# Earlier start of the attention score pipeline inside the last QKV projection group, with earlier query and key transposes

A Trainium2 kernel in Tile, reviewed for correctness before it was run.

## The reference

~~~python
import math
import jax, jax.numpy as jnp
from jax import lax
import numpy as np
D_MODEL = 1024
BATCH = 1
SEQ = 256
DEPTH = 2
DEC_BATCH = 1
DEC_SEQ = 1024
PAST_LEN = 128
N_MIXERS = 2
N_ATTN_LAYERS = (DEPTH + 1) // 2
N_CONV_LAYERS = DEPTH // 2
HEAD_DIM = 64
N_HEADS = D_MODEL // HEAD_DIM
N_KV_HEADS = 4
GROUP = N_HEADS // N_KV_HEADS
Q_DIM = N_HEADS * HEAD_DIM
KV_DIM = N_KV_HEADS * HEAD_DIM
QKV_DIM = Q_DIM + 2 * KV_DIM
Q_BLOCK = 128
GRID_W = 64
ROPE_AXIS_DIM = HEAD_DIM // 2
ROPE_THETA = 10000.0
CONV_WIDTH = 31
CONV_PAD = CONV_WIDTH // 2
FFN_DIM = ((8 * D_MODEL + 3 * 256 - 1) // (3 * 256)) * 256
RMS_EPS = 1e-6
LN_EPS = 1e-5
kernel_name = "hybrid_axial_gqa_conformer_encoder"
def _rms_norm(x, g):
    xf = x.astype(jnp.float32)
    y = xf * lax.rsqrt(jnp.mean(xf * xf, axis=-1, keepdims=True) + RMS_EPS)
    return (y * g.astype(jnp.float32)).astype(x.dtype)
def _layer_norm(x, g, b):
    xf = x.astype(jnp.float32)
    mu = jnp.mean(xf, axis=-1, keepdims=True)
    xc = xf - mu
    var = jnp.mean(xc * xc, axis=-1, keepdims=True)
    y = xc * lax.rsqrt(var + LN_EPS)
    return (y * g.astype(jnp.float32) + b.astype(jnp.float32)).astype(x.dtype)
def _axial_rope_tables(seq_len):
    rows = seq_len // GRID_W
    row_ids = jnp.repeat(jnp.arange(rows, dtype=jnp.float32), GRID_W)
    col_ids = jnp.tile(jnp.arange(GRID_W, dtype=jnp.float32), rows)
    inv_freq = ROPE_THETA ** (-jnp.arange(0, ROPE_AXIS_DIM, 2, dtype=jnp.float32) / ROPE_AXIS_DIM)
    ang_r = row_ids[:, None] * inv_freq[None, :]
    ang_c = col_ids[:, None] * inv_freq[None, :]
    return jnp.cos(ang_r), jnp.sin(ang_r), jnp.cos(ang_c), jnp.sin(ang_c)
def _rotate_half(x, cos, sin):
    f = x.shape[-1] // 2
    x1, x2 = x[..., :f], x[..., f:]
    c = cos[:, None, :]
    s = sin[:, None, :]
    return jnp.concatenate([x1 * c - x2 * s, x2 * c + x1 * s], axis=-1)
def _apply_axial_rope(x, tables):
    cos_r, sin_r, cos_c, sin_c = tables
    xf = x.astype(jnp.float32)
    xr = _rotate_half(xf[..., :ROPE_AXIS_DIM], cos_r, sin_r)
    xc = _rotate_half(xf[..., ROPE_AXIS_DIM:], cos_c, sin_c)
    return jnp.concatenate([xr, xc], axis=-1).astype(x.dtype)
def _attention(h, w_qkv, q_norm_g, k_norm_g, w_o):
    B, S, _ = h.shape
    qkv = h @ w_qkv
    q = qkv[..., :Q_DIM].reshape(B, S, N_HEADS, HEAD_DIM)
    k = qkv[..., Q_DIM:Q_DIM + KV_DIM].reshape(B, S, N_KV_HEADS, HEAD_DIM)
    v = qkv[..., Q_DIM + KV_DIM:].reshape(B, S, N_KV_HEADS, HEAD_DIM)
    tables = _axial_rope_tables(S)
    scale = 1.0 / math.sqrt(HEAD_DIM)
    q = _apply_axial_rope(_rms_norm(q, q_norm_g), tables) * jnp.asarray(scale, dtype=h.dtype)
    k = _apply_axial_rope(_rms_norm(k, k_norm_g), tables)
    n_blk = S // Q_BLOCK
    qb = q.reshape(B, n_blk, Q_BLOCK, N_KV_HEADS, GROUP, HEAD_DIM).transpose(1, 0, 2, 3, 4, 5)
    def one_block(q_blk):
        s = jnp.einsum('bqkgd,bskd->bkgqs', q_blk, k, preferred_element_type=jnp.float32)
        p = jax.nn.softmax(s, axis=-1).astype(v.dtype)
        return jnp.einsum('bkgqs,bskd->bqkgd', p, v)
    o = lax.map(one_block, qb)
    o = o.transpose(1, 0, 2, 3, 4, 5).reshape(B, S, Q_DIM)
    return o @ w_o
def _conformer_conv(h, w_in, b_in, dw_w, dw_b, ln_g, ln_b, w_out, b_out):
    C = h.shape[-1]
    u = h @ w_in + b_in
    a, gate = u[..., :C], u[..., C:]
    u = a * jax.nn.sigmoid(gate)
    u = lax.conv_general_dilated(
        u, dw_w[:, None, :], window_strides=(1,), padding=[(CONV_PAD, CONV_PAD)],
        dimension_numbers=('NWC', 'WIO', 'NWC'), feature_group_count=C) + dw_b
    u = jax.nn.silu(_layer_norm(u, ln_g, ln_b))
    return u @ w_out + b_out
def _swiglu(h, w_gate, w_up, w_down):
    return (jax.nn.silu(h @ w_gate) * (h @ w_up)) @ w_down
def _trunk(x, attn_norm_g, w_qkv, q_norm_g, k_norm_g, w_o,
           conv_norm_g, conv_w_in, conv_b_in, dw_w, dw_b, conv_ln_g, conv_ln_b, conv_w_out, conv_b_out,
           ffn_norm_g, w_gate, w_up, w_down, final_norm_g):
    for i in range(DEPTH):
        j = i // N_MIXERS
        if i % N_MIXERS == 0:
            x = x + _attention(_rms_norm(x, attn_norm_g[j]), w_qkv[j], q_norm_g[j], k_norm_g[j], w_o[j])
        else:
            x = x + _conformer_conv(_rms_norm(x, conv_norm_g[j]), conv_w_in[j], conv_b_in[j], dw_w[j], dw_b[j],
                                    conv_ln_g[j], conv_ln_b[j], conv_w_out[j], conv_b_out[j])
        x = x + _swiglu(_rms_norm(x, ffn_norm_g[i]), w_gate[i], w_up[i], w_down[i])
    return _rms_norm(x, final_norm_g)
def setup_inputs(seed: int = 0) -> dict:
    key = jax.random.key(seed)
    ks = jax.random.split(key, 24)
    f32 = jnp.float32
    def w(k, shape, fan_in):
        return jax.random.normal(k, shape, f32) * (fan_in ** -0.5)
    def gain(k, shape):
        return 1.0 + 0.02 * jax.random.normal(k, shape, f32)
    def bias(k, shape):
        return 0.02 * jax.random.normal(k, shape, f32)
    D, F, NA, NC = D_MODEL, FFN_DIM, N_ATTN_LAYERS, N_CONV_LAYERS
    return {
        "x_prompt": jax.random.normal(ks[0], (BATCH, SEQ, D), f32),
        "x_sample": jax.random.normal(ks[1], (DEC_BATCH, DEC_SEQ, D), f32),
        "attn_norm_g": gain(ks[2], (NA, D)),
        "w_qkv": w(ks[3], (NA, D, QKV_DIM), D),
        "q_norm_g": gain(ks[4], (NA, HEAD_DIM)),
        "k_norm_g": gain(ks[5], (NA, HEAD_DIM)),
        "w_o": w(ks[6], (NA, Q_DIM, D), Q_DIM),
        "conv_norm_g": gain(ks[7], (NC, D)),
        "conv_w_in": w(ks[8], (NC, D, 2 * D), D),
        "conv_b_in": bias(ks[9], (NC, 2 * D)),
        "dw_w": w(ks[10], (NC, CONV_WIDTH, D), CONV_WIDTH),
        "dw_b": bias(ks[11], (NC, D)),
        "conv_ln_g": gain(ks[12], (NC, D)),
        "conv_ln_b": bias(ks[13], (NC, D)),
        "conv_w_out": w(ks[14], (NC, D, D), D),
        "conv_b_out": bias(ks[15], (NC, D)),
        "ffn_norm_g": gain(ks[16], (DEPTH, D)),
        "w_gate": w(ks[17], (DEPTH, D, F), D),
        "w_up": w(ks[18], (DEPTH, D, F), D),
        "w_down": w(ks[19], (DEPTH, F, D), F),
        "final_norm_g": gain(ks[20], (D,)),
    }
def reference(x_prompt, x_sample, attn_norm_g, w_qkv, q_norm_g, k_norm_g, w_o,
              conv_norm_g, conv_w_in, conv_b_in, dw_w, dw_b, conv_ln_g, conv_ln_b, conv_w_out, conv_b_out,
              ffn_norm_g, w_gate, w_up, w_down, final_norm_g):
    y_prompt = _trunk(x_prompt, attn_norm_g, w_qkv, q_norm_g, k_norm_g, w_o,
                      conv_norm_g, conv_w_in, conv_b_in, dw_w, dw_b, conv_ln_g, conv_ln_b, conv_w_out, conv_b_out,
                      ffn_norm_g, w_gate, w_up, w_down, final_norm_g)
    y_sample = _trunk(x_sample, attn_norm_g, w_qkv, q_norm_g, k_norm_g, w_o,
                      conv_norm_g, conv_w_in, conv_b_in, dw_w, dw_b, conv_ln_g, conv_ln_b, conv_w_out, conv_b_out,
                      ffn_norm_g, w_gate, w_up, w_down, final_norm_g)
    return (y_prompt, y_sample)
_first_inputs = setup_inputs
def setup_inputs(seed=0):
    import zlib
    import numpy as np
    out = dict(_first_inputs(seed))
    spreads = {}
    factors = {'attn_norm_g': 8.0,
     'q_norm_g': 8.0,
     'k_norm_g': 8.0,
     'conv_norm_g': 29.365,
     'conv_b_in': 28.198,
     'dw_b': 23.344,
     'conv_ln_g': 36.487,
     'conv_ln_b': 35.28,
     'conv_b_out': 26.228,
     'ffn_norm_g': 2.845,
     'final_norm_g': 8.729}
    for name, (base, spread) in spreads.items():
        noise = np.random.default_rng([zlib.crc32(name.encode()), seed]).standard_normal(out[name].shape)
        drawn = base * np.exp(spread * noise) if base else spread * noise
        out[name] = __import__('jax').numpy.asarray(drawn.astype(out[name].dtype))
    for name, factor in factors.items():
        out[name] = (out[name] * factor).astype(out[name].dtype)
    return out
_narrow_inputs = setup_inputs
def setup_inputs(seed=0):
    out = dict(_narrow_inputs(seed))
    wider = {'conv_ln_g': 3.42, 'conv_ln_b': 3.35, 'conv_b_out': 3.33, 'final_norm_g': 3.33}
    for name, times in wider.items():
        mean = out[name].mean()
        out[name] = (mean + times * (out[name] - mean)).astype(out[name].dtype)
    return out
_drawn_inputs = setup_inputs
def setup_inputs(seed=0):
    import zlib
    import numpy as np
    out = dict(_drawn_inputs(seed))
    spreads = {}
    factors = {}
    for name, (base, spread) in spreads.items():
        noise = np.random.default_rng([zlib.crc32(name.encode()), seed]).standard_normal(out[name].shape)
        drawn = base * np.exp(spread * noise) if base else spread * noise
        out[name] = __import__('jax').numpy.asarray(drawn.astype(out[name].dtype))
    for name, factor in factors.items():
        out[name] = (out[name] * factor).astype(out[name].dtype)
    return out
~~~

## The kernel before

This version passed the check below.

Parts that the change does not touch are left out, as marked.

~~~python
from contextlib import ExitStack
import numpy as np
import concourse.bass as bass
import concourse.tile as tile
from concourse import mybir
from concourse.masks import make_identity
from concourse._compat import with_exitstack
F32 = mybir.dt.float32
F32R = mybir.dt.float32r
I32 = mybir.dt.int32
AF = mybir.ActivationFunctionType
ALU = mybir.AluOpType
AX = mybir.AxisListType
PSUM = bass.MemoryType.PSUM
DRAM = bass.MemoryType.DRAM
P = 128
D = 1024
NK = D // P
SP, SS = 256, 1024
T = SP + SS
NT = T // P
HD = 64
FF = 2816
CW = 31
PAD = CW // 2
RMS_EPS = 1e-6
LN_EPS = 1e-5
SLOT = 688
(R_CONV, R_F0, R_F1, R_DWB, R_LNG, R_LNB, R_BOUT, R_BA, R_BG, R_DW) = range(10)
NROW = R_DW + CW
class Half:
    def __init__(self, lo, hi):
        self.lo, self.hi = lo, hi
        self.len = hi - lo
        self.n = self.len // 2
        self.per = next(k for k in (3, 4) if self.n % k == 0 and self.n // k <= P)
        self.w = self.n // self.per
        self.nst = 2 * self.per
HA, HB = Half(0, 640), Half(640, 1280)
CA, CB = Half(0, 624), Half(624, 1280)
GAP = PAD + 1
WEIGHTS, RAW, THIRDS = 5, 4, 2
FOLLOW = 2
LAG = 7
EARLY = 2
AHEAD = 2
SLOTS, SQUARES, LOADS = 48, 3, 3
RATE, RATE0 = 5, 4
WAIT = 12
PE_ACT = {mybir.EngineType.PE, mybir.EngineType.Activation}
PE_DVE = {mybir.EngineType.PE, mybir.EngineType.DVE}
@with_exitstack
def trunk(ctx: ExitStack, tc: tile.TileContext, a: dict):
    nc = tc.nc
    V, S, PE, GP = nc.vector, nc.scalar, nc.tensor, nc.gpsimd
    dram = ctx.enter_context(tc.tile_pool(name="dram", bufs=1, space=DRAM))
    q_d = [dram.tile([T, D], F32, name=f"q_d{i}") for i in range(2)]
    o_d = dram.tile([D, T], F32, name="o_d")
    x_d = dram.tile([D, T], F32, name="x_d")
    u_d, c_d = (dram.tile([P, NK, SLOT], F32, name=name) for name in ("u_d", "c_d"))
    w7_d = {(m, f): dram.tile([P, 7, D], F32, name=f"w7_{m}_{f}") for m in ("w_gate", "w_up") for f in range(0, FF // P, 2)}
    const = ctx.enter_context(tc.tile_pool(name="const", bufs=1))
    small = ctx.enter_context(tc.tile_pool(name="small", bufs=4))
    wp = ctx.enter_context(tc.tile_pool(name="wp", bufs=1))
    ident = const.tile([P, P], F32, name="ident")
    make_identity(nc, ident)
    ident_r = const.tile([P, P], F32R, name="ident_r")
    V.tensor_copy(out=ident_r, in_=ident)
    mean_m = const.tile([P, P], F32, name="mean_m")
    GP.memset(mean_m, 1.0 / D)
    ones = const.tile([P, 1], F32, name="ones")
    GP.memset(ones, 1.0)
    cols = const.tile([P, NK, NROW], F32, name="cols")
# ... lines 74 to 79 left out
    def rsqrt_steps(v, shape, scale, eps):
        rows = shape[0]
        w = small.tile([P, 8], F32, name="rs_w")[:rows, :shape[1]]
        V.tensor_scalar(out=w, in0=v, scalar1=scale, scalar2=eps, op0=ALU.mult, op1=ALU.add)
        r = small.tile([P, 8], F32, name="rs_r", bufs=5)[:rows, :shape[1]]
        yield r
        for _ in newton(w, r, *(small.tile([P, 8], dt, name=f"rs_{n}")[:rows, :shape[1]]
# ... lines 87 to 110 left out
    def weights(src, g=None, room=None):
        raw = wp.tile([P, D], F32, tag="raw", bufs=RAW, name="raw")
# ... lines 113 to 115 left out
        hl = pool.tile([P, 2, D], F32R, tag=tag, bufs=bufs, name="hl")
# ... lines 117 to 122 left out
    def seven(src1, src2, keep=None):
        q = D // 2
        def parts(raw, at_k):
            n = 2 if at_k < 6 else 1
            if n == 2:
                hl = wp.tile([P, 2, D], F32R, tag="hl", bufs=WEIGHTS, name="hl")
            else:
                hl = hp.tile([P, 2, q], F32R, tag="h3", bufs=THIRDS, name="h3")
            flat = hl.rearrange("p h c -> p (h c)").bitcast(F32)
            if src1 is None:
                nc.sync.dma_start(flat, keep.rearrange("p n c -> p (n c)")[:, at_k * D:(at_k + n) * D])
                return hl
            split(hl[:, 0, :], hl[:, 1, :], raw)
            if keep is not None:
                nc.sync.dma_start(keep.rearrange("p n c -> p (n c)")[:, at_k * D:(at_k + n) * D], flat)
            return hl
        if src1 is None:
            t1, t3, t2, t4 = (parts(None, k) for k in (0, 2, 4, 6))
        else:
            a, b = (wp.tile([P, D], F32, tag="raw", bufs=RAW, name="raw") for _ in range(2))
# ... lines 143 to 145 left out
            third = hp.tile([P, q], F32, tag="third", bufs=THIRDS, name="third")
# ... lines 147 to 158 left out
    kvp = tc.alloc_tile_pool(name="kvp", bufs=1, side="right")
    k_h = kvp.tile([P, 4, T], F32R, name="k_h")
    k_l = kvp.tile([P, 4, T], F32R, name="k_l")
    v_hl = kvp.tile([P, NT, 4, 2, HD], F32R, name="v_hl")
    r_q = [[kvp.tile([P, NT // 2, 8], F32, name=f"r_q{cg}{b}") for b in range(2)] for cg in range(2)]
# ... lines 164 to 172 left out
    def load_q(j, qt0, nq):
        if "at" in pools:
            q = pools["at"].tile([P, 4, 2, P], F32R, tag="q", bufs=3, name="q")
        else:
            first = wp.tile([P, 2, D], F32R, tag="hl", bufs=WEIGHTS, name="qs").rearrange("p h c -> p (h c)")
# ... lines 178 to 184 left out
    def turn_q(j, qt0, nq, h):
# ... lines 186 to 188 left out
        ps = pool.tile([P, 512], F32R, tag=tag, name="trq")
# ... lines 190 to 192 left out
        if q2 is None:
            q2 = pools["at"].tile([P, 512], F32R, tag=f"q2{h}", bufs=2, name=f"q2{h}")
        S.copy(out=q2[:, :w], in_=ps[:, :w].bitcast(F32))
        q2s[j, qt0, h] = q2
    class Unit:
# ... lines 198 to 207 left out
        def score(self, n, midway):
            s = pools["s"].tile([P, 1024], F32, tag="s", name="s")
            runs = [(h, i, m * self.w + c, c) for m, (h, i) in enumerate(self.tiles[n])
                    for c in range(0, self.w, 512)]
            e = min(self.w, 512)
            for r, (h, i, at_c, c) in enumerate(runs):
                if 2 * r == len(runs):
                    midway()
                for part, kk in enumerate((k_h, k_l)):
                    PE.matmul(s[:, at_c:at_c + e], q2s[self.j, self.qt0, h][:, i * P:(i + 1) * P],
                              kk[:, self.g, self.kt0 * P + c:self.kt0 * P + c + e], start=part == 0, stop=part == 1)
            self.s[n] = s
        def peak(self, n):
            nm = small.tile([P, 4], F32, name="nm")
            s = self.s[n]
            for k, (h, i) in enumerate(self.tiles[n]):
                b, i = divmod(self.qt0 + i, NT // 2)
                head = self.j % 4 * 2 + h
                c = slice(k * self.w, (k + 1) * self.w)
                V.tensor_scalar(out=s[:, c], in0=s[:, c], scalar1=r_q[self.j // 4][b][:, i, head:head + 1],
                                scalar2=None, op0=ALU.mult, op1=ALU.min, accum_out=nm[:, k:k + 1])
            self.nm[n] = nm
        def soft(self, n):
            m = len(self.tiles[n])
            s, nm = self.s.pop(n), self.nm.pop(n)
            if "at" in pools:
                p = pools["at"].tile([P, 1024], F32, tag="p", bufs=12, name="p")
            elif len(early) < RAW:
                p = wp.tile([P, D], F32, tag="raw", bufs=RAW, name="p")
                early.append(p)
            else:
                if len(early) == RAW:
                    early.append(wp.tile([P, 2, D], F32, tag="hl", bufs=WEIGHTS, name="p"))
                    p = early[-1][:, 0]
                else:
                    p = early[-1][:, 1]
                early.append(early[-1])
            l = small.tile([P, 4], F32, name="l")
            for i in range(m):
                c = slice(i * self.w, (i + 1) * self.w)
                S.activation(out=p[:, c], in_=s[:, c], func=AF.Exp, bias=nm[:, i:i + 1], scale=-1.0,
                             accum_out=l[:, i:i + 1])
            self.l[n] = (p, l)
        def scale(self, n):
            m = len(self.tiles[n])
            p, l = self.l.pop(n)
            rl = small.tile([P, 4], F32, name="rl")
            V.reciprocal(out=rl[:, :m], in_=l[:, :m])
            for i in range(m):
                c = slice(i * self.w, (i + 1) * self.w)
                GP.tensor_scalar(out=p[:, c], in0=p[:, c], scalar1=rl[:, i:i + 1], scalar2=1.0, op0=ALU.mult,
                                 op1=ALU.mult)
                self.p[n * m + i] = p[:, c]
        def turn(self, kt):
            ps = pools["t"][0].tile([P, 512], F32, tag="pt", name="pt")
            for n in range(4):
                PE.transpose(ps[:, n * P:(n + 1) * P], self.p[n][:, kt * P:(kt + 1) * P], ident)
            ph = pools["at"].tile([P, 512], F32R, tag="ph", bufs=3, name="ph")
            pl = pools["at"].tile([P, 512], F32R, tag="pl", bufs=3, name="pl")
            split(ph, pl, ps)
            self.pt[kt] = (ph, pl)
        def values(self, kt):
            if kt == 0:
                self.o = pools["o"].tile([P, 512], F32, tag="o", name="o")
            vv = v_hl[:, self.kt0 + kt, self.g].rearrange("p l d -> p (l d)")
            ph, pl = self.pt.pop(kt)
            PE.matmul(self.o, vv, ph, start=kt == 0, stop=False)
            PE.matmul(self.o, vv, pl, start=False, stop=kt == self.nk - 1)
            if kt < self.nk - 1:
                return
            os_ = pools["at"].tile([P, 512], F32, tag="os", bufs=3, name="os")
            S.copy(out=os_, in_=self.o)
            lo = pools["at"].tile([HD, 512], F32, tag="lo", bufs=2, name="lo")
            nc.sync.dma_start(lo, os_[HD:, :])
            GP.tensor_tensor(out=lo, in0=os_[:HD, :], in1=lo, op=ALU.add)
            c0, w = self.qt0 * P, self.nq * P
            if self.h is None:
                nc.sync.dma_start(o_d[self.j * P:(self.j + 1) * P, c0:c0 + w].rearrange("(h d) t -> d h t", h=2),
                                  lo.rearrange("d (h t) -> d h t", h=2))
            else:
                r0 = self.j * P + self.h * HD
                nc.sync.dma_start(o_d[r0:r0 + HD, c0:c0 + w], lo)
    us = [Unit(u) for u in units]
    steps = [(u, kt) for u in us for kt in range(u.nk)]
    tiles = [(u, n) for u in us for n in range(len(u.tiles))]
    lead = 6 + LAG
    WAT = [len(steps) - 40 - i for i in range(2)]
    loads = {}
    for k, (u, n) in enumerate(tiles):
        if n == 0 and u.h in (None, 0):
            loads.setdefault(max(2 * k - lead - 6, -lead), []).append((load_q, u))
            for h in range(2):
                at_k = 2 * k - lead - 2 + (h * 2 * len(u.tiles) if u.h is not None else h)
                loads.setdefault(max(at_k, -lead), []).append((lambda j, q, n, h=h: turn_q(j, q, n, h), u))
    def attention():
        begin = loads[-lead]
        for what, u in begin:
            if what is load_q:
                what(u.j, u.qt0, u.nq)
        loads[-lead] = [e for e in begin if e[0] is not load_q]
        yield
        past = [None, None]
        for s in range(-lead, len(steps)):
            fresh = None
            def queries():
                for what, u in loads.pop(s, ()):
                    what(u.j, u.qt0, u.nq)
            if s < 0:
                queries()
            if (s + lead) % 2 == 0 and (s + lead) // 2 < len(tiles):
                u, n = fresh = tiles[(s + lead) // 2]
                u.score(n, queries)
                u.peak(n)
            queries()
            if 0 <= s + AHEAD < len(steps):
                u, kt = steps[s + AHEAD]
                u.turn(kt)
            if past[1] is not None:
                past[1][0].soft(past[1][1])
            if past[0] is not None:
                past[0][0].scale(past[0][1])
            past = [past[1], fresh]
            if s >= 0:
                u, kt = steps[s]
                u.values(kt)
                if s >= LAG:
                    next(pools["late"], None)
                if (u.qt0, kt, u.j, u.h) == (6, 7, js[0], 1):
                    for k in range(NK):
                        if k % 3 == 0:
                            o_a.append(wp.tile([P, 3, 640], F32, tag="hl", bufs=WEIGHTS, name="o_a"))
                        nc.sync.dma_start(o_a[-1][:, k % 3, :], o_d[k * P:(k + 1) * P, HA.lo:HA.hi])
                if s in WAT:
                    c = slice(len(w_a) * P, (len(w_a) + 1) * P)
                    w_a.append(weights(a["w_o"][0][:, c].rearrange("(k p) c -> p k c", p=P)))
            yield
    attend = attention()
    qt = tc.alloc_tile_pool(name="qt", bufs=2, space=PSUM, side="right")
    with tc.tile_pool(name="qa", bufs=1) as qa, tc.tile_pool(name="qm", bufs=4, space=PSUM) as qm, \
            tc.manual_schedule(engines=PE_ACT):
        rs = {}
        def load_x(t):
            x = qa.tile([P, D], F32, tag="x", bufs=2, name="x")
            (nc.sync if t < 2 else nc.gpsimd).dma_start(x, x_rows(t))
            return x
        def room():
            return qa.tile([P, 2, NK, P], F32R, tag="hn", bufs=5, name="hn")
        def prep(t, x=None, hl=None):
            x = load_x(t) if x is None else x
            ps = qt.tile([P, NK, P], F32, tag="tr", name="tr")
            for k in range(NK):
                PE.transpose(ps[:, k, :], x[:, k * P:(k + 1) * P], ident)
            hl = room() if hl is None else hl
            split(hl[:, 0], hl[:, 1], ps)
            ss = small.tile([P, 1], F32, name="ss")
            S.activation(out=x, in_=x, func=AF.Square, accum_out=ss)
            if t >= NT // 2:
                S.copy(out=x, in_=ps.rearrange("p k t -> p (k t)"))
                nc.scalar.dma_start(x_d[:, t * P:(t + 1) * P].rearrange("(k p) t -> p k t", p=P),
                                 x.rearrange("p (k t) -> p k t", k=NK))
            r = kvp.tile([P, 2], F32, tag="r", bufs=NT, name="r")
            V.tensor_copy(out=r[:, 0:1], in_=rsqrt(ss, (P, 1), 1.0 / D, RMS_EPS))
            V.scalar_tensor_tensor(out=r[:, 1:2], in0=r[:, 0:1], scalar=1.0 / HD, in1=r[:, 0:1], op0=ALU.mult,
                                   op1=ALU.mult)
            rs[t] = r
            return hl
        x0, h0 = load_x(0), room()
        grow = qa.tile([P, 512], F32, tag="t2", bufs=1, name="grow")[:NK, :P]
        nc.scalar.dma_start(grow, a["attn_norm_g"][0].rearrange("(k p) -> k p", p=P))
        g_ps = qt.tile([P, NK], F32, tag="tr", name="g_ps")
        PE.transpose(g_ps, grow, ident[:NK, :NK])
        g_col = qa.tile([P, NK], F32, name="g_col")
        S.copy(out=g_col, in_=g_ps)
        hns = [prep(0, x0, h0)]
        seq = [(0, 2), (0, 0), (0, 1), (1, 1), (1, 2), (1, 0)]
        use = [0, 4, 8, 8, 12, 16]
        blocks = [(cg, k2) for cg in (2, 0, 1, 2, 0) for k2 in range(NK // 2)]
        got = []
        def fetch(n):
            while len(got) < min(n, len(blocks)):
                cg, k2 = blocks[len(got)]
                src = a["w_qkv"][0, k2 * 256:(k2 + 1) * 256, cg * 512:(cg + 1) * 512]
# ... lines 390 to 395 left out
        raws = qa.tile([P, 2, 8, HD], F32, tag="x", bufs=2, name="raws")
# ... lines 397 to 399 left out
        def tables(name, scale):
            g = qa.tile([P, HD], F32, name=f"g_{name}")
# ... lines 402 to 404 left out
            c = qa.tile([P, 8, HD], F32, name=f"c_{name}")
            s = qa.tile([P, 8, HD], F32, name=f"s_{name}")
# ... lines 407 to 414 left out
        def rope(ps, nh, t, tabs, ss, adder=GP):
# ... lines 416 to 418 left out
            sq = qa.tile([P, 512], F32, tag="sq", bufs=1, name="sq")[:, :w]
            S.activation(out=sq, in_=ps, func=AF.Square)
            V.tensor_reduce(out=ss, in_=sq.rearrange("p (h d) -> p h d", d=HD), axis=AX.X, op=ALU.add)
            t1 = qa.tile([P, 512], F32, tag="t1", bufs=2, name="t1")[:, :w]
            V.tensor_tensor(out=t1.rearrange("p (h d) -> p h d", d=HD), in0=ps.rearrange("p (h d) -> p h d", d=HD),
                            in1=c[:, pt:pt + 1, :].to_broadcast([P, nh, HD]), op=ALU.mult)
            t2 = qa.tile([P, 512], F32, tag="t2", bufs=1, name="t2")[:, :w]
            t24 = t2.rearrange("p (n x h f) -> p n x h f", x=2, h=2, f=16)
            p4 = ps.rearrange("p (n x h f) -> p n x h f", x=2, h=2, f=16)
            s4 = s.rearrange("p t (x h f) -> p t x h f", x=2, h=2)
            for h in range(2):
                V.tensor_tensor(out=t24[:, :, :, h, :], in0=p4[:, :, :, 1 - h, :],
                                in1=s4[:, pt:pt + 1, :, h, :].to_broadcast([P, nh, 2, 16]), op=ALU.mult)
            adder.tensor_tensor(out=t1, in0=t1, in1=t2, op=ALU.add)
            return t1.rearrange("p (h d) -> p h d", d=HD)
        qtabs = tables("q_norm_g", 0.125)
        ktabs = tables("k_norm_g", 1.0)
        def project(hl, ws):
            ps = qm.tile([P, 512], F32, tag="mm", name="mm")
            for k in range(NK):
                wh, wl = ws[k]
                PE.matmul(ps, hl[:, 0, k, :], wh, start=k == 0, stop=False)
                PE.matmul(ps, hl[:, 0, k, :], wl, start=False, stop=False)
                PE.matmul(ps, hl[:, 1, k, :], wh, start=False, stop=k == NK - 1)
            return ps
        def columns():
            rows = wp.tile([P, D], F32, tag="raw", bufs=RAW, name="rows")
            for r, (name, i) in enumerate((("conv_norm_g", 0), ("ffn_norm_g", 0), ("ffn_norm_g", 1), ("dw_b", 0),
                                           ("conv_ln_g", 0), ("conv_ln_b", 0), ("conv_b_out", 0))):
                nc.sync.dma_start(rows[r:r + 1, :], a[name][i:i + 1, :])
            nc.sync.dma_start(rows[R_BA:R_BG + 1, :], a["conv_b_in"][0].rearrange("(r c) -> r c", c=D))
            nc.sync.dma_start(rows[R_DW:NROW, :], a["dw_w"][0])
            pc = qt.tile([P, NK, P], F32, tag="tr", name="pc")
            for ct in range(NK):
                PE.transpose(pc[:, ct, :NROW], rows[:NROW, ct * P:(ct + 1) * P], ident[:NROW, :NROW])
            S.copy(out=cols, in_=pc[:, :, :NROW])
        half = NT // 2
        sums = {}
        def finish(ps, t, cg):
            if cg < 2:
                b, i = divmod(t, half)
                if i == 0:
                    ending = (cg, b) == seq[-1][::-1]
                    sums[cg, b] = (kvp if ending else qa).tile([P, half, 8], F32, tag="sums", bufs=1 if ending else 2,
                                                               name="sums")
                ss = sums[cg, b][:, i]
                ending = (cg, b) == seq[-1][::-1]
                adder = V if ending and t == NT - 1 else GP
                qf = rope(ps, 8, t, qtabs, ss, adder)
                V.tensor_scalar(out=ss, in0=ss, scalar1=rs[t][:, 1:2], scalar2=RMS_EPS, op0=ALU.mult, op1=ALU.add)
                qs = qa.tile([P, 8, 2, HD], F32R, tag="qs", bufs=2, name="qs")
                def store():
                    S.copy(out=qs[:, :, 0, :], in_=qf)
                    adder.tensor_tensor(out=qs[:, :, 1, :], in0=qf, in1=qs[:, :, 0, :].bitcast(F32), op=ALU.subtract)
                    eng = nc.gpsimd if ending and t >= NT - 2 else nc.sync
                    eng.dma_start(q_d[cg][t * P:(t + 1) * P, :], qs.rearrange("p h l d -> p (h l d)").bitcast(F32))
                turns.append([1 if ending and i > 1 else FOLLOW, store])
                if i < half - 1:
                    return
                work = kvp.tile([P, 3, half, 8], F32, tag="work", bufs=1, name="work")
                def factors_q():
                    r = r_q[cg][b]
                    yield from newton(sums[cg, b], r, work[:, 0].bitcast(I32), work[:, 1].bitcast(I32), work[:, 2])
                    for k in range(half):
                        V.tensor_scalar(out=r[:, k], in0=r[:, k], scalar1=rs[b * half + k][:, 0:1], scalar2=-1.0,
                                        op0=ALU.mult, op1=ALU.mult)
                        yield
                if ending:
                    pools["late"] = factors_q()
                else:
                    for _ in factors_q():
                        pass
                return
            kd = qa.tile([P, 4, 2, HD], F32, tag="kd", bufs=1, name="kd")
            ss = small.tile([P, 8], F32, name="ssh")[:, :4]
            kf = rope(ps[:, :256], 4, t, ktabs, ss)
            r = rsqrt(ss, (P, 4), rs[t][:, 1:2], RMS_EPS)
            V.tensor_scalar(out=r, in0=r, scalar1=rs[t][:, 0:1], scalar2=None, op0=ALU.mult)
            for l in range(2):
                GP.tensor_tensor(out=kd[:, :, l, :], in0=kf, in1=r.unsqueeze(2).to_broadcast([P, 4, HD]), op=ALU.mult)
            pv = ps[:, 256:].rearrange("p (g d) -> p g d", d=HD)
            split_scaled(v_hl[:, t, :, 0, :], v_hl[:, t, :, 1, :], pv, rs[t][:, 0:1])
            def turn():
                pk = qm.tile([P, 4, P], F32, tag="mm", name="pk")
                for g in range(4):
                    PE.transpose(pk[:, g, :], kd[:, g].rearrange("p h d -> p (h d)"), ident)
                split(k_h[:, :, t * P:(t + 1) * P], k_l[:, :, t * P:(t + 1) * P], pk)
            turns.append([FOLLOW, turn])
        turns = []
        done = None
        def turn_due():
            for e in turns:
                e[0] -= 1
            while turns and turns[0][0] <= 0:
                turns.pop(0)[1]()
        for n, (b, cg) in enumerate(seq):
            for i in range(half):
                t = b * half + i
                if i == 0:
                    fetch(use[n] + 4)
                if (n, i) == (len(seq) - 1, 0):
                    qt.release()
                    pools["s"] = tc.alloc_tile_pool(name="as", bufs=2, reuse_waits="tile", space=PSUM, side="right")
                    pools["t"] = qm, "mm"
                ws = [w for pair in got[use[n]:use[n] + 4] for w in pair]
                now = (project(hns[t], ws), t, cg)
                if n == 0 and len(hns) < half:
                    hns.append(prep(len(hns)))
                if b == 0 and cg == 1:
                    hns.append(prep(half + i))
                turn_due()
                if (n, i) == (len(seq) - 3, 1):
                    columns()
                if done is not None:
                    finish(*done)
                done = now
                if n < len(seq) - 1 and i > 0:
                    fetch(min(use[n + 1] + i, use[n] + 7))
                if n == len(seq) - 1:
                    for _ in range(EARLY if i else 1):
                        next(attend)
        next(attend)
        finish(*done)
        next(attend)
        for _, turn in turns:
            turn()
        next(attend)
    with tc.tile_pool(name="at", bufs=1, reuse_waits="tile") as at, \
            tc.tile_pool(name="ap", bufs=2, reuse_waits="tile", space=PSUM) as ap_, \
            tc.tile_pool(name="ao", bufs=2, reuse_waits="tile", space=PSUM) as ao_, \
            tc.manual_schedule(engines=PE_DVE | PE_ACT):
        pools.update(at=at, o=ao_, t=(ap_, "pt"))
        for _ in attend:
            pass
    pools["s"].release()
    kvp.release()
    sp = ctx.enter_context(tc.tile_pool(name="sp", bufs=SLOTS, reuse_waits="tile"))
    pp = ctx.enter_context(tc.tile_pool(name="pp", bufs=4, reuse_waits="tile", space=PSUM))
    hp = ctx.enter_context(tc.tile_pool(name="hp", bufs=1, reuse_waits="tile"))
    def slot(name, dt=F32):
        return sp.tile([P, SLOT], dt, tag="s", name=name)
    def loaded(name):
        return sp.tile([P, SLOT], F32, tag="ld", bufs=LOADS, name=name)
    def acc(name):
        return pp.tile([P, 2, 512], F32, tag="acc", name=name)
    def two(t, half):
        return t[:, :half.len].rearrange("p (c n) -> p c n", c=2)
    def mm(ps, wcol, acts, n, first, last):
        nk = len(acts)
        for k in range(nk):
            wh, wl = wcol(k)
            h, l = acts[k]
            for wt, xs, end in ((wh, (h, l), False), (wl, (h,), True)):
                for xi, x in enumerate(xs):
                    for c in range(2):
                        PE.matmul(ps[:, c, :n], wt, x[:, c * n:(c + 1) * n],
                                  start=first and k == 0 and not end and xi == 0, stop=last and k == nk - 1 and end)
    def wkp(src, c0, ready=None):
        hl = ready or weights(src[:, c0:c0 + P].rearrange("(k p) c -> p k c", p=P))
        return lambda k: (hl[:, 0, k * P:(k + 1) * P], hl[:, 1, k * P:(k + 1) * P])
    def hl_pair(name):
        return slot(name + "h", F32R), slot(name + "l", F32R)
    class Total:
        def __init__(self, ln):
            self.ln, self.tot, self.count = ln, None, 0
        def add(self, x):
            self.count += 1
            new = sp.tile([P, SLOT], F32, tag="sq", bufs=SQUARES, name="sq")[:, :self.ln]
            S.activation(out=new, in_=x[:, :self.ln], func=AF.Square)
            if self.tot is None:
                self.tot = new
            else:
                eng = GP if self.count % 2 else V
                eng.tensor_tensor(out=self.tot, in0=self.tot, in1=new, op=ALU.add)
    def stats(xs, half, eps, box, wait=2):
        tot = Total(half.len)
        for x in xs:
            tot.add(x)
        for _ in range(wait):
            yield
        yield from factors(tot, half, eps, box)
    def factors(tot, half, eps, box):
        st = acc("st")[:, 0, :half.nst]
        for j in range(half.nst):
            PE.matmul(st[:half.w, j:j + 1], tot.tot[:, j * half.w:(j + 1) * half.w], ones, start=True, stop=True)
        box.append(rsqrt(st[:half.w, :], (half.w, half.nst), 1.0 / D, eps))
        yield
    def spread(r, half):
        bc = acc("bc")
        for j in range(half.nst):
            c, i = divmod(j, half.per)
            PE.matmul(bc[:, c, i * half.w:(i + 1) * half.w], r[:, j:j + 1].to_broadcast([half.w, P]),
                      ident[:half.w, :half.w], start=True, stop=True)
        return bc[:, :, :half.n]
    def norm(xs, half, row, out, box=None):
        if box is None:
            box = []
            yield from stats(xs, half, RMS_EPS, box)
            yield
        bc = spread(box[0], half)
        past = None
        for ct in range(NK + 1):
            now = None
            if ct < NK:
                f = slot("hf")
                V.scalar_tensor_tensor(out=two(f, half), in0=two(xs[ct], half), scalar=col(ct, row), in1=bc,
                                       op0=ALU.mult, op1=ALU.mult)
# ... lines 626 to 676 left out
    def product(ps, left, right, first):
        for k, ((wh, wl), (h, l)) in enumerate(zip(left, right)):
            PE.matmul(ps, wh, h, start=first and k == 0, stop=False, skip_group_check=True)
            PE.matmul(ps, wh, l, start=False, stop=False, skip_group_check=True)
            PE.matmul(ps, wl, h, start=False, stop=k == len(right) - 1, skip_group_check=True)
# ... lines 682 to 716 left out
    def attn_out(half, os_, xs, each, cts=range(NK), halves=False):
        for ct in cts:
# ... lines 719 to 737 left out
            if half is HA:
                px = acc("px").rearrange("p c n -> p (c n)")
                for i in range(NT // 2):
                    PE.transpose(px[:, i * P:(i + 1) * P], xt[:, i, :], ident)
                S.copy(out=x[:, :half.len], in_=px[:, :half.len])
# ... lines 743 to 748 left out
    def ffn(layer, hn, xs, half, groups, closing=None, each=None, load=False):
# ... lines 750 to 782 left out
        def down(fs, seen):
            wd = [weights(a["w_down"][layer, f * P:(f + 1) * P, :].unsqueeze(1)) for f in fs]
            acts = [hs.pop(f) for f in fs]
            for ct in range(NK):
# ... lines 787 to 789 left out
                V.tensor_tensor(out=two(xs[ct], half), in0=pd[:, :, :n], in1=two(xs[ct], half), op=ALU.add)
                if each is not None and fs[-1] == last:
                    each(ct)
                if ct % 2:
# ... lines 794 to 796 left out
        for fs in groups:
            ending = fs[-1] == last
            if paired:
                g = up2(fs[0])
                yield next(g)
                if ending:
                    yield from g
# ... lines 804 to 806 left out
            else:
                early = fs if closing is not None and ending else fs[:1]
                yield from ups(early)
                if prev is not None:
                    yield from down(prev, len(early) == len(fs) and ending)
                yield from ups(fs[len(early):])
            prev = fs
# ... lines 814 to 842 left out
    halo = hp.tile([P, NK, 2 * PAD + 1], F32, name="halo")
    def conv_in(hn, half, us):
        at_a = half is HA
        cuts = ((0, SP), (SP, half.len)) if at_a else ((0, half.n), (half.n, half.len))
        for ct in range(NK):
# ... lines 848 to 857 left out
            for part in range(2):
                w = wkp(a["conv_w_in"][0], part * D + ct * P)
                ps = acc("ci")
                for k in range(NK):
                    wh, wl = w(k)
                    h, l = hn[k]
                    for wt, xx, end in ((wh, (h, l), False), (wl, (h,), True)):
                        for xi, x in enumerate(xx):
                            for c, (lo, hi) in enumerate(cuts):
                                PE.matmul(ps[:, c, :hi - lo], wt, x[:, lo:hi],
                                          start=k == 0 and not end and xi == 0, stop=k == NK - 1 and end)
                out.append(ps)
                if part == 0:
# ... lines 871 to 891 left out
    def conv_mid(us, ln, box):
        grid = Half(0, ln)
        tot = None
        for ct in range(NK):
# ... lines 896 to 905 left out
            if tot is None:
                tot = sp.tile([P, SLOT], F32, tag="sq", bufs=SQUARES, name="tot")
# ... lines 908 to 958 left out
    gf = hp.tile([P, D], F32, tag="row", name="gf")
    nc.scalar.dma_start(gf, a["final_norm_g"].unsqueeze(0).to_broadcast([P, D]))
    def final(tot, half):
# ... lines 962 to 975 left out
        for j in range(half.nst):
# ... lines 977 to 981 left out
            lo, hi = half.lo + j * w, half.lo + (j + 1) * w
            m = min(max(SP, lo), hi)
            for c in (slice(0, 512), slice(512, D)):
                y = sp.tile([P, SLOT], F32, tag="sq", bufs=SQUARES, name="yo")[:, :512]
# ... lines 986 to 992 left out
    def close(layer, rest, xs, half):
# ... lines 994 to 996 left out
        def turn(lo, hi):
# ... lines 998 to 1001 left out
            ss = small.tile([P, 8], F32, name="ssh")
# ... lines 1003 to 1015 left out
        def advance(steps):
            while running and steps:
                g = running.pop(0)
                if next(g, running) is not running:
                    running.append(g)
                steps -= 1
        running, tiles = [], []
        for c in range(2):
            t = slice(c * n, (c + 1) * n)
            for ct in range(NK):
                o = slice(ct * P, (ct + 1) * P)
                pd = acc("pd")[:, 0, :n]
                for k, (_, (h, l)) in enumerate(rest):
                    for p, x in ((0, h), (0, l), (1, h)):
                        PE.matmul(pd, wd[k][:, p, o], x[:, t], start=k == 0 and p == 0 and x is h,
                                  stop=k == len(rest) - 1 and p == 1)
                if ct % 2 == 1 and tiles:
                    running.append(turn(*tiles.pop(0)))
                V.tensor_tensor(out=xs[ct][:, t], in0=pd, in1=xs[ct][:, t], op=ALU.add)
                if ct > 2:
# ... lines 1036 to 1039 left out
        for lo, hi in tiles:
            running.append(turn(lo, hi))
            advance(3)
        advance(1000)
# ... lines 1044 to 1049 left out
    def both(a, b, rate):
        for _ in a:
            for _ in range(rate):
                next(b, None)
            yield
        while True:
            for _ in range(rate):
                next(b, None)
            yield
    def drive(main, bg=None, rate=1, early=None, rate0=1, finish=True):
        for seen in main:
            if early is not None and not seen:
                for _ in range(rate0):
                    next(early, None)
                continue
            for _ in early or ():
                pass
            for _ in range(rate if bg is not None else 0):
                next(bg, None)
        if finish:
            for _ in bg or ():
# ... lines 1071 to 1131 left out
_INS = ["x_prompt", "x_sample", "attn_norm_g", "w_qkv", "q_norm_g", "k_norm_g", "w_o", "conv_norm_g", "conv_w_in",
        "conv_b_in", "dw_w", "dw_b", "conv_ln_g", "conv_ln_b", "conv_w_out", "conv_b_out", "ffn_norm_g", "w_gate",
        "w_up", "w_down", "final_norm_g"]
_OUTS = [("y_prompt", (1, SP, D)), ("y_sample", (1, SS, D))]
def kernel(**inputs):
# ... lines 1137 to 1140 left out
    for name in _INS:
        arr = np.ascontiguousarray(inputs[name])
        arrays[f"in_{name}_dram"] = arr
        aps[name] = nc.dram_tensor(f"in_{name}_dram", arr.shape, mybir.dt.from_np(arr.dtype), kind="ExternalInput").ap()
    tab = rope_tables()
    arrays["in_rope_dram"] = tab
    aps["rope"] = nc.dram_tensor("in_rope_dram", tab.shape, F32, kind="ExternalInput").ap()
    for i, (name, shape) in enumerate(_OUTS):
        aps[name] = nc.dram_tensor(f"out_{i}_dram", shape, F32, kind="ExternalOutput").ap()
# ... lines 1150 to 1154 left out
~~~

## The change

The last group of QKV projections already runs the first attention steps between its projections. This version issues those steps before each projection instead of after it, so that the first score tiles start one trip earlier and the tensor engine has ready work. To make this possible, the transpose of the last key tile is due one trip sooner. The second head's early query transpose is also pulled forward to at most step 6 of the lead-in.

~~~diff
--- before.py
+++ after.py
@@ -297,8 +297,10 @@
         if n == 0 and u.h in (None, 0):
             loads.setdefault(max(2 * k - lead - 6, -lead), []).append((load_q, u))
             for h in range(2):
                 at_k = 2 * k - lead - 2 + (h * 2 * len(u.tiles) if u.h is not None else h)
+                if at_k < 0 and h == 1:
+                    at_k = min(at_k, -lead + 6)
                 loads.setdefault(max(at_k, -lead), []).append((lambda j, q, n, h=h: turn_q(j, q, n, h), u))
     def attention():
         begin = loads[-lead]
         for what, u in begin:
@@ -502,9 +504,9 @@
                 pk = qm.tile([P, 4, P], F32, tag="mm", name="pk")
                 for g in range(4):
                     PE.transpose(pk[:, g, :], kd[:, g].rearrange("p h d -> p (h d)"), ident)
                 split(k_h[:, :, t * P:(t + 1) * P], k_l[:, :, t * P:(t + 1) * P], pk)
-            turns.append([FOLLOW, turn])
+            turns.append([1 if t == NT - 1 else FOLLOW, turn])
         turns = []
         done = None
         def turn_due():
             for e in turns:
@@ -520,8 +522,11 @@
                     qt.release()
                     pools["s"] = tc.alloc_tile_pool(name="as", bufs=2, reuse_waits="tile", space=PSUM, side="right")
                     pools["t"] = qm, "mm"
                 ws = [w for pair in got[use[n]:use[n] + 4] for w in pair]
+                if n == len(seq) - 1:
+                    for _ in range(EARLY if i else 1):
+                        next(attend)
                 now = (project(hns[t], ws), t, cg)
                 if n == 0 and len(hns) < half:
                     hns.append(prep(len(hns)))
                 if b == 0 and cg == 1:
@@ -533,11 +538,8 @@
                     finish(*done)
                 done = now
                 if n < len(seq) - 1 and i > 0:
                     fetch(min(use[n + 1] + i, use[n] + 7))
-                if n == len(seq) - 1:
-                    for _ in range(EARLY if i else 1):
-                        next(attend)
         next(attend)
         finish(*done)
         next(attend)
         for _, turn in turns:
~~~

## The check

The check is the build for the chip, then a run in the instruction-level simulator with its race detector on. The run must end, and the outputs must be finite and agree with the reference within bounds. The ways it can end:

A. it passes
B. a data race: two accesses to the same memory (SBUF, PSUM or DRAM) that nothing orders, a PSUM bank conflict among them
C. a semaphore race: a wait that different increments can meet, or an increment or clear that is not ordered with a wait and can change what the wait sees
D. deadlock or hang: instructions wait on each other for ever, whether the build finds the cycle, the simulator stops, or the run times out
E. NaN or inf turns up in an output or on the way
F. wrong values: finite, but they differ from the reference by more than the check allows
G. a read of memory that was never written or still holds another tile's data, or an access out of bounds
H. the build refuses the kernel: no space, an operand or instruction that the hardware rules do not allow, or a check of the builder such as low-precision accumulation
I. the chip stops the program with an error

## The review, before the run

The change moves program order only. No tile gains a new shape, tag or buffer count. The questions are whether a read now precedes its write in the code, and whether the fixed PE and ACT order can lock against slots.

**Keys against scores (`k_h`, `k_l`).** Call the trips of the last group i = 0..4, each with projection Pi, `turn_due` Ti and `finish` Fi.
- The key for t=9 is finished in F0. Before, its turn had count 2 and ran in T2, while steps 0 and 1 ran after F1. Tile 0 was therefore already scored before key 9 existed. Since that version passed, tile 0 must be a prompt unit that reads only t=0,1.
- Now trip 0 only preloads queries, and steps 0,1 follow F0. Steps 2,3 follow F1, 4,5 follow F2, and 6,7 follow F3.
- Key 8 is appended with 2 in trip 4 of the previous group, becomes 1 in T0 and 0 in T1. Key 9 is appended in F0 with 1 and becomes 0 in T1. `turns.pop(0)` runs 8, then 9.
- Tile 1, at step 2, comes after T1, so every key it can need is written first.

**`kd`, `bufs=1`.** This place deserves the least trust. `kd` for t=9 is written by GpSimd in F0, but its slot is freed only by key 8's transposes in T1. Key 9's transposes now follow directly in the same T1. The chain is PE key 8, GpSimd `kd`, PE key 9. The GpSimd write needs `kf` and `r` from F0 and nothing that PE or ACT issues after key 9. PE stalls, but there is no cycle, because GpSimd is outside `PE_ACT`.

**PSUM tag "mm", 4 slots.**
- Query turns in step 0 find P0 held until F1. The previous projection's readers are all in F0, already earlier in ACT order.
- In T1, P0 and P1 are held, which leaves two slots for keys 8 and 9. Earlier query turns free theirs with `S.copy`, which is earlier in ACT order.
- P0's `Square` comes after key 9's split on ACT, and key 9 does not need P0's slot.

**PSUM "as", 2 slots.** Tile k+2 is scored at step 2k+4 and `soft(k)` runs at step 2k+1. The spacing is unchanged. The banks came from `qt`, last used by `columns()` two groups earlier.

**`wp` "hl" and "raw".**
- `fetch(use[n] + 4)` still runs before the preload, so the order of first writes in tag "hl" is unchanged.
- Blocks 16 to 19 are read until P4, so the query tiles never depended on P0 for a slot. Moving them before P0 takes nothing away.
- `p` in "raw" needs the slots of blocks 16 to 19, which are split before P0.
- The fifth `p`, which takes an "hl" tile, is at step 9. Steps 8, 9 and 10 remain where they were, after P4.

**Counts of `next(attend)`.** 1 + 4×2 + 3 = 12 both before and after. The hand-over to the `at` pool therefore falls at the same step.

**Query turns.** `min(at_k, -lead + 6)` changes only h=1 entries that were due later than step 6. Loads are at step max(2k−6, 0). For k=6 the load and turn share step 6, with `load_q` appended first. The early path allocates 2048 columns: 1024 for q and, by size, 512 for each q2. The hidden lines should therefore supply q2 for both heads without `pools["at"]`. Key −7 is popped by the `if s < 0` call, so no entry is lost.

**Query data in DRAM.** The cg=1 stores finish in the preceding group. Sample units of cg=0 cannot be early, since `r_q[0][1]` is produced by `late` after step 0. The preload reads no unstored row.

**Synchronisation and numerics.** Tile derives every semaphore from this order. Arithmetic and accumulation flags are the same.

What remains is the hidden text of `load_q`, `turn_q` and the unit list.

A 0.88, B 0.02, C 0.01, D 0.04, E 0.005, F 0.015, G 0.015, H 0.01, I 0.005

Forecast: A

## The result

The version passed the check. It also gave the right result on a Trainium2 chip.

## An earlier try

An earlier version of this change read memory that it had not written, or went out of bounds:

~~~text
RuntimeError: Attempt to read data for sbuf tensor k_h_109 (id: 11) accessed memory that's partially uninitialized
~~~

From that version to this one:

~~~diff
--- before.py
+++ after.py
@@ -499,19 +499,19 @@
             for l in range(2):
                 GP.tensor_tensor(out=kd[:, :, l, :], in0=kf, in1=r.unsqueeze(2).to_broadcast([P, 4, HD]), op=ALU.mult)
             pv = ps[:, 256:].rearrange("p (g d) -> p g d", d=HD)
             split_scaled(v_hl[:, t, :, 0, :], v_hl[:, t, :, 1, :], pv, rs[t][:, 0:1])
             def turn():
                 pk = qm.tile([P, 4, P], F32, tag="mm", name="pk")
                 for g in range(4):
                     PE.transpose(pk[:, g, :], kd[:, g].rearrange("p h d -> p (h d)"), ident)
                 split(k_h[:, :, t * P:(t + 1) * P], k_l[:, :, t * P:(t + 1) * P], pk)
-            turns.append([FOLLOW, turn])
+            turns.append([1 if t == NT - 1 else FOLLOW, turn])
         turns = []
         done = None
         def turn_due():
             for e in turns:
                 e[0] -= 1
             while turns and turns[0][0] <= 0:
                 turns.pop(0)[1]()
         for n, (b, cg) in enumerate(seq):
             for i in range(half):
~~~

## Which parts matter

Each of these was run through the same check:

- the change without its part at lines 301 to 301 (from `loads.setdefault(max(at_k, -lead), []).append((lambda j, q, n, h=h: tu`) of the kernel before: passed the check
- the change without its part at lines 506 to 506 (from `turns.append([FOLLOW, turn])`) of the kernel before: read memory that it had not written, or went out of bounds ("RuntimeError: Attempt to read data for sbuf tensor k_h_109 (id: 11) accessed memory that's partially uninitialized")
- the change without its part at lines 524 to 524 (from `now = (project(hns[t], ws), t, cg)`) of the kernel before: passed the check

## Why

The change moves the first attention steps ahead of the projection in each trip of the last group. The place that decides it is the order of the last key tile's write against the first score that reads it.

**`k_h`, `k_l` for t = 9.** Each trip i of the last group now runs the attention steps, then the projection, then `turn_due()`, then `finish(*done)`.
- `finish` works one trip late, so key 9's turn is appended in trip 0 and key 8's in the last trip of the group before.
- With `turns.append([1 if t == NT - 1 else FOLLOW, turn])`, key 9's count reaches 0 in trip 1's `turn_due()`. Key 8, appended with 2, reaches 0 there as well. It stands first in the list, so `turns.pop(0)[1]()` runs 8 and then 9.
- Trip 0 issues only the query preload. Trip 1 issues steps 0 and 1, before its `turn_due()`. Trip 2 issues steps 2 and 3, and step 2 scores tile 1.
- So both splits into `k_h` and `k_l` precede tile 1 in the code, and Tile can order the reads after them.

**The small slip.** With `[FOLLOW, turn]`, key 9 would be turned in trip 2's `turn_due()`, after steps 2 and 3. The earlier try and the run without this part both stopped with "Attempt to read data for sbuf tensor k_h_109 (id: 11) accessed memory that's partially uninitialized". A read placed before the first write has no write to wait for.

Only tiles 0 and 1 are scored before that point. In the passing version tile 0 is scored before keys 8 and 9 are turned, so it reads neither. By this count the read that failed is tile 1's. In the kernel before, steps 2 and 3 stood at the end of trip 2, just after key 9's turn.

**`kd`, one buffer.** Both key turns now run in one `turn_due()`. PE transposes key 8, GpSimd then fills `kd` for key 9, and PE transposes key 9. The GpSimd writes need only `kf` and `r`, which come from `finish` in trip 0. The wait therefore runs one way, and the pass agrees.

**Query turns.** The line `at_k = min(at_k, -lead + 6)` touches only entries with `at_k < 0` and `h == 1`. A unit starting at tile k loads at step max(2k − 6, 0). At the limit, k = 6, load and turn share step 6, and `load_q` was appended first. At k = 7 with `u.h` None, `at_k` is 0 and is not clamped. A bound that caught it would put the turn at step 6, before the load at step 8 (not run). The run without this part passed, so the pass does not depend on the clamp.

**Counts.** The number of `next(attend)` calls before the `at` pool opens is 1 + 4·2 + 3 = 12 in both versions. The `load_q` and `soft` calls before that point, which allocate from `wp`, are therefore the same ones.

**What the evidence leaves open.** The run without the part at line 524 passed. As listed, it does not restore the calls deleted further down. If so, only three calls precede the `at` pool, and that run is not the old placement. Nothing shown measures time, so whether the earlier start or the clamp gains anything is open. Parts of `Unit`, `load_q` and `turn_q` are left out.

## On a chip

A simulator pass alone would leave open whether the version gives the right result on silicon. The stated result closes this for the run made, since the version gave the right result on a Trainium2 chip. No timing is shown, so the gain on the chip stays open.

## The review in hindsight

The forecast was right, and the deciding step was the right one: "Tile 1, at step 2, comes after T1, so every key it can need is written first." It came from counting the turn delays of keys 8 and 9 trip by trip. The runs show that this margin is exactly what the one-trip-earlier turn buys.

There are one omission and one real flaw. First, the review gave the least trust to `kd`, where its argument was right, and did not say that with the old delay tile 1 would come before key 9's turn. That was the one place where a slip was later shown to fail, and the same count shows it.

Second, it argued from the old version's pass that "tile 0 must be a prompt unit that reads only t=0,1". In the old order, key 8 was already turned before steps 0 and 1, so that pass rules out only a read of key 9. The new order also needs tile 0 not to read key 8. The conclusion holds if a score tile spans all keys of its sequence, so that a sample tile would need both keys. The review left that link unstated.

## What to carry to other kernels

When a consumer is moved earlier inside a software-pipelined loop, recount every delay list that feeds it: write down the trip in which each producer is due and the first trip in which its data is read. An automatic dependency tracker orders a read after writes that precede it in the code; here a first write that came later left the read on uninitialised memory. In the old order key 9's turn stood in the same trip as the read, ahead of it; moving the consumer from the end of a trip to its start uses up such a margin.
